# A change to a kernel

A Trainium2 kernel in raw Bass. Each change is traced through the code before it is run; then its result is given, and at the end why.

## The inputs

From the reference program:

~~~python
D_MODEL = 1024
BATCH = 1
SEQ = 256
DEPTH = 2
GRID_W = 64
HEAD_DIM = 64
N_HEADS_TOTAL = D_MODEL // HEAD_DIM
GROUP_HEADS = N_HEADS_TOTAL // 4
GROUP_KV_HEADS = GROUP_HEADS // 2
GQA_GROUP = GROUP_HEADS // GROUP_KV_HEADS
MIX_WIDTH = 4 * GROUP_HEADS * HEAD_DIM
ROPE_THETA = 10000.0
NORM_EPS = 1e-6
Q_BLOCK = 128
NEG_INF = -1e30
NA_WIN_ROWS = 8
NA_WIN_COLS = 16
MLA_Q_RANK = D_MODEL // 4
MLA_KV_RANK = D_MODEL // 8
MLA_NOPE = HEAD_DIM
MLA_ROPE = HEAD_DIM // 2
MLA_V = HEAD_DIM
SW_WINDOW = 128
D_FF = 2816
CONV_W = 3
SPLIT_SIZES = (
    GROUP_HEADS * HEAD_DIM, GROUP_HEADS * HEAD_DIM, GROUP_HEADS * HEAD_DIM,
    MLA_Q_RANK, MLA_KV_RANK, MLA_ROPE,
    GROUP_HEADS * HEAD_DIM, GROUP_KV_HEADS * HEAD_DIM, GROUP_KV_HEADS * HEAD_DIM,
    GROUP_HEADS * HEAD_DIM, GROUP_KV_HEADS * HEAD_DIM, GROUP_KV_HEADS * HEAD_DIM,
)
IN_COLS = sum(SPLIT_SIZES)
HEAD_DIM_2 = D_MODEL // 16
SB_HEADS = 6
ML_HEADS = 6
SG_GROUPS = 4
IN_WIDTH = sum(IN_SIZES)
def setup_inputs(seed=0):
    out = dict(first_inputs(seed))
    for name, value in second_inputs(seed + 1).items():
        if name != "x":
            out[name + "_2"] = value
    return out
def setup_inputs(seed=0):
    import zlib
    import numpy as np
    out = dict(_drawn_inputs(seed))
    spreads = {}
    factors = {'mla_q_gain': 2.866,
     'ax_q_gain': 3.139,
     'ax_k_gain': 3.065,
     'sw_sink': 8.0,
     'conv_b': 4.167,
     'norm1_g_2': 4.338,
     'sb_qn_g_2': 8.0,
     'sb_kn_g_2': 8.0,
     'ml_conv_b_2': 8.0,
     'ml_i_b_2': 64.0,
     'sg_vn_g_2': 8.0,
     'sg_b_2': 8.0,
     'out_g_2': 5.346,
     'norm2_g_2': 8.0}
    for name, (base, spread) in spreads.items():
        noise = np.random.default_rng([zlib.crc32(name.encode()), seed]).standard_normal(out[name].shape)
        drawn = base * np.exp(spread * noise) if base else spread * noise
        out[name] = jnp.asarray(drawn.astype(out[name].dtype))
    for name, factor in factors.items():
        out[name] = (out[name] * factor).astype(out[name].dtype)
    return out
~~~

## The kernel

This version passes the check below. Parts that the changes do not touch are left out, as marked.

~~~python
from contextlib import ExitStack
import numpy as np
import concourse.bass as bass
from concourse import mybir
F32 = mybir.dt.float32
F32R = mybir.dt.float32r
BF16 = mybir.dt.bfloat16
U32 = mybir.dt.uint32
ALU = mybir.AluOpType
ACT = mybir.ActivationFunctionType
AX = mybir.AxisListType.X
P = 128
T = 256
NT = T // P
D = 1024
KD = D // P
L = 2
HD = 64
# ... lines 19 to 35 left out
NSET = 16
PH = 8
TOPK = 16
NKEY = 128
def plan_of(sizes):
    plan, at = {}, 0
    for name, width in sizes:
        plan[name] = (at, width)
        at += width
    return plan, at
CONST, NCONST = plan_of([("ident", P), ("iota", P), ("tril_t", P), ("suffix", P), ("ones", P)])
CONST1, NCONST1 = plan_of([("mask_na", 2 * T), ("mask_sw", 2 * T), ("cos_full", 2 * 32), ("sin_full", 2 * 32),
                           ("cos_mla", 2 * 16), ("sin_mla", 2 * 16), ("cos_row", 2 * 16), ("sin_row", 2 * 16),
                           ("cos_col", 2 * 16), ("sin_col", 2 * 16)])
CONST2, NCONST2 = plan_of([("strict01", 2 * T), ("strict_big", 2 * T), ("causal_big", 2 * T),
                           ("pick", NH6 * P)])
def build(nc, a, out, dbg=None, blocks=(1, 2)):
# ... lines 53 to 68 stand in the diff
        row_loaded = [nc.alloc_semaphore(f"row_loaded{s}") for s in range(SLOTS)]
        semaphores = {}
        numbers_used = set()
        def S(name):
            if name not in semaphores:
                semaphores[name] = nc.alloc_semaphore(name)
                numbers_used.add(semaphores[name].num)
            return semaphores[name]
        def clear_all():
            nums = sorted(numbers_used)
            assert nums == list(range(nums[0], nums[-1] + 1)), nums
            nc.all_engine_barrier(sems_to_clear=range(nums[0], nums[-1] + 1))
        def view(ap, *dims, off=0):
            return bass.AP(ap.tensor, ap.offset + off, [list(ap.ap[0])] + [list(d) for d in dims])
        EXTRA_AT = ARENA_N - max(NCONST1, NCONST2)
        def const(name, *dims, parts=P, off=0):
            for plan, base in ((CONST, None), (CONST1, EXTRA_AT), (CONST2, EXTRA_AT)):
                if name in plan:
                    at, width = plan[name]
                    ap = CON[0:parts, at:at + width] if base is None else ARENA[0:parts, base + at:base + at + width]
# ... lines 89 to 95 stand in the diff
            ap = arena(at, n)
# ... lines 97 to 107 stand in the diff
            mm(out_ap, w_lo, x_hi, start=False, stop=False, skip_group_check=True)
            return mm(out_ap, w_hi, x_lo, start=False, stop=stop, skip_group_check=True)
        with nc.Block() as b:
            @b.sync
            def _(sp):
                sp.dma_start(CON[:, :], a["consts"][:, :]).then_inc(S("set_up_loaded"), 16)
                sp.dma_start(X[:, :, :], a["x"][0].rearrange("(t p) d -> p t d", p=P)
                             ).then_inc(S("set_up_loaded"), 16)
                sp.dma_start(GAINS[:, :, :, :], a["norm_gains"]).then_inc(S("set_up_loaded"), 16)
                sp.wait_ge(S("set_up_loaded"), 48)
            @b.vector
            def _(dve):
                nc.vector.memset(ZERO[:, :], 0.0)
                nc.vector.memset(HALF[:, :], -0.5)
        def pool_rstd(pool, ss, scale, n):
            nc.gpsimd.tensor_scalar(ss, ss, scale, EPS, ALU.mult, ALU.add)
            pool.drain()
            shape = [c for _, c in list(ss.ap)[1:]]
            h = view(HALF[:, 0:n], *([(shape[1], shape[0]), (1, shape[1])] if len(shape) == 2 else [(1, n)]))
            return nc.gpsimd.tensor_tensor(ss, ss, h, ALU.pow)
        def norm_to_ht(tag, l, which, xn_at, junk_at, extra_loads=None, raw=None):
            xn = shaped(xn_at, NT, D)
            junk = shaped(junk_at, NT, D)
            ss = STAT[:, 0:NT]
            def gain(k):
                return GAINS[:, which, l, k:k + 1]
            with nc.Block() as b:
                if extra_loads:
                    @b.sync
                    def _(sp):
                        extra_loads(sp)
                @b.scalar
                def _(act):
                    for t in range(NT):
                        nc.scalar.activation(junk[:, t, :], X[:, t, :], ACT.Square,
                                             accum_out=ss[:, t:t + 1]).then_inc(S(tag + "_squares"), 1)
                    for k in range(KD):
# ... lines 145 to 147 left out
                        nc.scalar.mul(HT_HI[:, k, :], bank[k][:, 0:T], gain(k)).then_inc(S(tag + "_hi"), 1)
                @b.gpsimd
                def _(pool):
                    for t in range(NT):
                        pool.wait_ge(S(tag + "_squares"), t + 1)
                        pool_rstd(pool, ss[:, t:t + 1], 1.0 / D, 1).then_inc(S(tag + "_rstd"), 1)
# ... lines 154 to 166 left out
                def _(pe):
                    turn_all(pe, tag, xn)
        def turn_all(pe, tag, src):
            for t in range(NT):
                pe.wait_ge(S(tag + "_xn"), t + 1)
                for k in range(KD):
                    last = nc.tensor.transpose(bank[k][:, t * P:(t + 1) * P], src[:, t, k * P:(k + 1) * P], ident)
                    if t == NT - 1:
                        last.then_inc(S(tag + "_turned"), 1)
        PIECES, PIECE_N = 8, 2 * 512
        UNITS, UNIT_N = 8, 2 * 512
# ... lines 178 to 182 left out
        def linear(tag, w_view, raw_at, unit_at, chunks, dst_of, preloaded=0, extra_loads=None, extra_dve=None):
# ... lines 184 to 191 left out
            def raw(n):
                q = n // 2
                at = raw_at + (q % PIECES) * PIECE_N + (n % 2) * 512
                return arena(at, chunks[n // KD][2])
            def empty(eng, copy, who, c):
                mine = [m for m, (cc, _) in enumerate(fills) if cc == c and ("act", "dve")[m % 2] == who]
                if mine:
                    eng.wait_ge(S(tag + "_used"), KD * (c + 1))
                for m in mine:
# ... lines 201 to 206 left out
                    copy(to, frm).then_inc(S(f"{tag}_taken_{who}"), 1)
            with nc.Block() as b:
                @b.sync
                def _(sp):
                    if extra_loads:
                        extra_loads(sp)
                    for q in range(preloaded, n_units // 2):
                        if q >= PIECES:
                            sp.wait_ge(S(tag + "_lo"), 2 * (q - PIECES) + 2)
                        linear_load(sp, tag, w_view, raw_at, chunks, q)
                @b.scalar
                def _(act):
                    for n in range(n_units):
# ... lines 220 to 224 left out
                        nc.scalar.copy(unit(n)[0], raw(n)).then_inc(S(tag + "_hi"), 1)
# ... lines 226 to 260 left out
        def add_normed(tag, m, gain, gain_sem, junk, last_x_store=None):
            ss = STAT[:, 0:NT]
            with nc.Block() as b:
                @b.scalar
                def _(act):
                    for t in range(NT):
                        nc.scalar.activation(junk[:, t, :], m[:, t, :], ACT.Square,
                                             accum_out=ss[:, t:t + 1]).then_inc(S(tag + "_squares"), 1)
                @b.gpsimd
                def _(pool):
                    pool.wait_ge(S(tag + "_squares"), NT)
                    pool_rstd(pool, ss, 1.0 / D, NT).then_inc(S(tag + "_rstd"), 1)
# ... lines 273 to 293 left out
        def first_layer(l):
            Z_AT = 0
            RING_AT = Z_AT + NT * IN1
            UNIT_AT = RING_AT + PIECES * PIECE_N
            at = UNIT_AT + UNITS * UNIT_N
            def take(n):
                nonlocal at
                at += n
                assert at <= EXTRA_AT, at
                return at - n
# ... lines 304 to 334 left out
            def early_loads(sp):
                for q in range(PIECES):
                    linear_load(sp, "in1", w_in, RING_AT, in_chunks, q)
                sp.dma_start(ARENA[:, EXTRA_AT:EXTRA_AT + NCONST1], a["consts1"][:, :]).then_inc(S("prep_params"), 16)
# ... lines 339 to 347 left out
                sp.dma_start(arena(bias_at, 4 * NT * T), a["rpb_rows"][l, :, :]).then_inc(S("rpb_loaded"), 16)
# ... lines 349 to 370 left out
            with nc.Block() as b:
                @b.sync
                def _(sp):
                    for q in range(PIECES):
                        linear_load(sp, "out1", w_out, RING_AT, out_chunks, q)
                @b.scalar
                def _(act):
                    junk = shaped(mixed_at + 1600, 256)
                    for t in range(NT):
                        nc.scalar.activation(junk, z[:, t, B_CQ:B_CQ + 256], ACT.Square,
                                             accum_out=ssB[:, t:t + 1])
                        act.drain()
                        nc.scalar.activation(junk[:, 0:128], z[:, t, B_CKV:B_CKV + 128], ACT.Square,
                                             accum_out=ssB[:, 2 + t:3 + t])
# ... lines 385 to 522 left out
            with nc.Block() as b:
                @b.tensor
                def _(pe):
# ... lines 526 to 535 left out
                    def turn(h):
# ... lines 537 to 562 left out
                def _(dve):
                    def scaled(h):
# ... lines 565 to 570 left out
                        sc = scale_of[kind]
                        if kind in ("na", "sw"):
                            add = bias[:, i, :, :] if kind == "na" else const("mask_sw", (T, NT), (1, T))
# ... lines 574 to 612 left out
                def _(pool):
                    for h in range(NHD):
                        pool.wait_ge(S("att_recip"), h + 1)
                        nc.gpsimd.tensor_scalar(p_sb[:, h % 3, 1, :], p_sb[:, h % 3, 1, :], sums[:, h, 1:2], None,
                                                ALU.mult).then_inc(S("att_probs_pool"), 1)
# ... lines 618 to 679 left out
            with nc.Block() as b:
# ... lines 681 to 726 left out
                def _(act):
# ... lines 728 to 749 left out
                    def gelu(s, j):
                        act.wait_ge(S("conv_ready"), j)
                        nc.scalar.activation(ge[s], cc[s][:, 0, :], ACT.Gelu_apprx_tanh).then_inc(S("gelu_ready"), 1)
# ... lines 753 to 828 left out
        def second_layer(l):
            at = 0
            def take(n):
                nonlocal at
                at += n
                assert at <= EXTRA_AT, at
                return at - n
            z = shaped(take(NT * Z2), NT, Z2)
            RING_AT = take(PIECES * PIECE_N)
            UNIT_AT = take(UNITS * UNIT_N)
# ... lines 839 to 891 left out
            with nc.Block() as b:
                @b.sync
                def _(sp):
                    for q in range(PIECES):
                        linear_load(sp, "out2", w_out, RING_AT, out_chunks, q)
# ... lines 897 to 936 left out
                def _(dve):
# ... lines 938 to 977 left out
                    for g in range(6):
                        dve.wait_ge(S("sb_hi"), g + 1)
                        tt(sb_lo[:, g, :], bank[g % 4][:, 0:T], sb_hi[:, g, :], ALU.subtract).then_inc(S("sb_lo"), 1)
# ... lines 981 to 1016 left out
            with nc.Block() as b:
                @b.tensor
                def _(pe):
# ... lines 1020 to 1024 left out
                    def sb_scores(h):
                        if h >= 2:
                            pe.wait_ge(S("sb_scaled"), h - 1)
                        rows = slice((h % 2) * HD, (h % 2 + 1) * HD)
                        scores(bank[h % 2], sb_hi[rows, h // 2, :], sb_lo[rows, h // 2, :],
                               sb_hi[rows, 3 + h // 2, :], sb_lo[rows, 3 + h // 2, :]).then_inc(S("sb_scores"), 1)
                    def ml_scores(h):
# ... lines 1032 to 1038 left out
                        rows = slice((h % 2) * HD, (h % 2 + 1) * HD)
                        scores(bank[h % 2], HT_HI[rows, h // 2, :], HT_LO[rows, h // 2, :],
                               HT_HI[rows, 3 + h // 2, :], HT_LO[rows, 3 + h // 2, :]).then_inc(S("ml_scores"), 1)
# ... lines 1042 to 1082 left out
                def _(dve):
# ... lines 1084 to 1092 left out
                    def softplus(h):
                        dve.wait_ge(S("sb_log"), h + 1)
                        stt(lg[h], zs[h], 0.0, lg[h], ALU.max, ALU.add).then_inc(S("sb_softplus"), 1)
# ... lines 1096 to 1106 left out
                    for h in range(NH6):
# ... lines 1108 to 1117 left out
                        tt(lg[h], two(bank[2 + h % 2]), zs[h], ALU.subtract).then_inc(S("sb_arg"), 1)
# ... lines 1119 to 1157 left out
                def _(act):
# ... lines 1159 to 1174 left out
                    for h in range(NH6):
# ... lines 1176 to 1178 left out
                        nc.scalar.activation(sb_wt[h % 2], lg[h], ACT.Exp, scale=-1.0).then_inc(S("sb_weight"), 1)
# ... lines 1180 to 1183 left out
            with nc.Block() as b:
# ... lines 1185 to 1187 left out
                def _(act):
                    for t in range(NT):
                        nc.scalar.activation(sq16[:, t, :], ycat[:, t, :], ACT.Square).then_inc(S("y_squares"), 1)
                    for k in range(KD):
                        act.wait_ge(S("y_turned"), k + 1)
                        nc.scalar.mul(HT_HI[:, k, :], bank[k][:, 0:T], gain(k)).then_inc(S("y_hi"), 1)
                @b.vector
                def _(dve):
# ... lines 1196 to 1207 left out
                    for k in range(KD):
                        dve.wait_ge(S("y_hi"), k + 1)
                        nc.vector.scalar_tensor_tensor(HT_LO[:, k, :], bank[k][:, 0:T], gain(k), HT_HI[:, k, :],
                                                       ALU.mult, ALU.subtract)
                @b.gpsimd
                def _(pool):
                    for t in range(NT):
                        pool.wait_ge(S("y_sums"), t + 1)
                        pool_rstd(pool, ss16[:, 16 * t:16 * t + 16], 1.0 / HD, 16).then_inc(S("y_rstd"), 1)
                @b.tensor
                def _(pe):
                    turn_all(pe, "y", ycat)
            m = shaped(xn_at, NT, D)
            def add_x(dve):
                dve.wait_ge(S("out2_taken_act"), 2)
                dve.drain()
                nc.vector.tensor_tensor(X[:, :, :], X[:, :, :], m[:, :, :], ALU.add)
            linear("out2", w_out, RING_AT, UNIT_AT, out_chunks,
                   lambda kind, t, n0, w: m[:, t, n0:n0 + w], preloaded=PIECES, extra_dve=add_x)
            peer(l)
            clear_all()
# ... lines 1229 to 1524 stand in the diff
            for semaphore in semaphores.values():
                nc.release_semaphore(semaphore)
            semaphores.clear()
        if 2 in blocks:
            with nc.Fori(0, L) as l:
                second_layer(l)
        with nc.Block() as b:
            @b.sync
            def _(sp):
                sp.dma_start(out[0].rearrange("(t p) d -> p t d", p=P), X[:, :, :]).then_inc(S("stored"), 16)
                sp.wait_ge(S("stored"), 16)
def constants():
    c = [np.zeros((P, n), np.float32) for n in (NCONST, NCONST1, NCONST2)]
    def put(name, value):
        for array, plan in zip(c, (CONST, CONST1, CONST2)):
            if name in plan:
                at, width = plan[name]
# ... lines 1542 to 1552 left out
    before = tok[:, :, None] < keys
# ... lines 1554 to 1570 left out
def lay_out(i):
# ... lines 1572 to 1586 left out
    rows = np.stack([window[:, :, 7 - q:11 - q] for q in range(4)], axis=2)
# ... lines 1588 to 1620 left out
~~~

## The check

Each version is built for the chip and then run in the instruction-level simulator with its race detector on. The run must end, and the outputs must be finite and agree with the reference within bounds. A version can fail by a data race, a semaphore race, a deadlock, NaN or inf, wrong values, a read of memory that it has not written, or a refusal by the build. The simulator fills memory that was never written with NaN and refuses most reads of bytes that still belong to an earlier tile.

## Change 1, to the kernel above

~~~diff
--- before.py
+++ after.py
@@ -53,16 +53,15 @@
     with ExitStack() as ctx:
         sb = lambda name, shape, dt=F32: ctx.enter_context(nc.sbuf_tensor(name, shape, dt))
         X = sb("X", [P, NT, D])
-        HT_HI = sb("HT_HI", [P, KD, T], F32R)
-        HT_LO = sb("HT_LO", [P, KD, T], F32R)
         CON = sb("CON", [P, NCONST])
         ZERO = sb("ZERO", [P, 512], BF16)
         STAT = sb("STAT", [P, 192])
         HALF = sb("HALF", [P, 64])
         GAINS = sb("GAINS", [P, 5, L, KD])
         ARENA_N = 45824
+        HT_AT = ARENA_N
         arena_bytes = -(-nc.sbuf_base // 32) * 32
-        ARENA = sb("ARENA", [P, ARENA_N])
+        ARENA = sb("ARENA", [P, ARENA_N + 2 * KD * T])
         part_tensors = {}
         bank = [ctx.enter_context(nc.psum_tensor(f"bank{i}", [P, 512], F32)) for i in range(8)]
         SLOTS = 12
@@ -89,7 +88,7 @@
                     return view(ap, *dims, off=off) if dims else ap
         ident = const("ident")
         def arena(at, n, parts=P):
-            assert at + n <= ARENA_N, (at, n)
+            assert at + n <= ARENA_N + 2 * KD * T, (at, n)
             return ARENA[0:parts, at:at + n]
         def shaped(at, *shape):
             n = int(np.prod(shape))
@@ -97,11 +96,13 @@
             strides = [int(np.prod(shape[i + 1:])) for i in range(len(shape))]
             return view(ap, *zip(strides, shape))
         def parts(at, n):
-            assert at + n <= ARENA_N, (at, n)
+            assert at + n <= ARENA_N + 2 * KD * T, (at, n)
             if (at, n) not in part_tensors:
                 part_tensors[at, n] = nc.alloc_sbuf_tensor_at(f"PARTS{at}_{n}", [P, n], F32R,
                                                               offset=arena_bytes + 4 * at)
             return part_tensors[at, n][:, :]
+        HT_HI = view(parts(HT_AT, KD * T), (T, KD), (1, T))
+        HT_LO = view(parts(HT_AT + KD * T, KD * T), (T, KD), (1, T))
         def mm3(out_ap, w_hi, w_lo, x_hi, x_lo, start, stop):
             mm = nc.tensor.matmul
             mm(out_ap, w_hi, x_hi, start=start, stop=False, skip_group_check=True)
@@ -1229,296 +1230,292 @@
         def peer(l):
             QUAD = 4
             NPICK = PH * TOPK
-            ROW_AT = 0
-            slot = [arena(ROW_AT + s * 2 * D, 2 * D) for s in range(SLOTS)]
+            units = [(t, h) for t in range(NT) for h in range(PH)]
+            rows = [(t, h * TOPK + k) for t, h in units for k in range(TOPK)]
+            NQ = len(rows) // QUAD
+            PER_UNIT = TOPK // QUAD
+            AHEAD = 2
+            table = a["uv_rows"]
+            slot = [arena(s * 2 * D, 2 * D) for s in range(SLOTS)]
             at = SLOTS * 2 * D
             def take(n):
                 nonlocal at
                 at += n
                 assert at <= ARENA_N, at
                 return at - n
-            HT = shaped(take(KD * T), KD, T)
+            HT = shaped(HT_AT, KD, T)
             q_ring = [shaped(take(2 * T), 2, T) for _ in range(2)]
             wq_at = take(4 * 1024)
             keys_at = take(NSET * NKEY)
             keysT = shaped(keys_at, PH, 2, NKEY)
-            sc = [shaped(take(4 * NKEY), 2, NT, NKEY) for _ in range(2)]
-            rest = shaped(take(4 * NKEY), 2, NT, NKEY)
-            sv = shaped(take(64), 2, NT, TOPK)
-            siu = shaped(take(64), 2, NT, TOPK).bitcast(U32)
-            si = [shaped(take(64), 2, NT, TOPK) for _ in range(2)]
-            best = shaped(take(2 * T), NT, T)
-            rest2 = shaped(take(2 * T), NT, T)
-            bv = shaped(take(32), NT, TOPK)
-            bpu = shaped(take(32), NT, TOPK).bitcast(U32)
-            ku = shaped(take(64), 2, NT, TOPK).bitcast(U32)
-            kf = [shaped(take(64), 2, NT, TOPK) for _ in range(2)]
-            eq = [shaped(take(1024), 2, NT * TOPK, TOPK) for _ in range(2)]
-            idx = shaped(take(2 * NT * (PH + 1) * TOPK), 2, NT, PH + 1, TOPK)
-            gate = shaped(take(T), NT, PH, TOPK)
-            pad = arena(take(16), 1)
+            sc = [shaped(take(4 * NKEY), 2, NT, NKEY) for _ in range(PH)]
+            rest = shaped(take(2 * NKEY), 2, NKEY)
+            sv = shaped(take(2 * TOPK), 2, TOPK)
+            siu = shaped(take(2 * TOPK), 2, TOPK).bitcast(U32)
+            si = shaped(take(2 * TOPK), 2, TOPK)
+            best = arena(take(T), T)
+            rest2 = arena(take(T), T)
+            bv = arena(take(TOPK), TOPK)
+            bpu = arena(take(TOPK), TOPK).bitcast(U32)
+            ku = shaped(take(2 * TOPK), 2, TOPK).bitcast(U32)
+            kf = shaped(take(2 * TOPK), 2, TOPK)
+            eq = shaped(take(2 * TOPK * TOPK), 2, TOPK, TOPK)
+            idx = shaped(take(2 * TOPK), 2, TOPK)
+            number = arena(take(TOPK), TOPK)
+            gate = shaped(take(T), NT, NPICK)
+            gate_sum = arena(take(len(units)), len(units))
             xn_at = take(NT * D)
             xn = shaped(xn_at, NT, D)
-            number = shaped(take(T), NT, NPICK)
             picked = shaped(take(T), NT, NPICK).bitcast(U32)
             dots = shaped(take(T), NT, NPICK)
             gelu_dots = shaped(take(T), NT, NPICK)
             diag = [arena(take(P), P) for _ in range(2 * QUAD)]
             base = arena(take(16), 1)
-            gain_row = arena(ROW_AT, D)
-            junk = shaped(ROW_AT + D, NT, D)
-            def load_wq(sp, c, s):
+            gain_row = arena(0, D)
+            junk = shaped(D, NT, D)
+            ss = STAT[:, 0:NT]
+            def load_wq(sp, c):
+                s = c % 4
                 sp.dma_start(arena(wq_at + s * 1024, 1024), a["wq_tiles"][l, c, :, :]).then_inc(S(f"wq_loaded{s}"), 16)
-            ss = STAT[:, 0:NT]
+            def loads_a_layer(i):
+                return 16 * len(range(i % SLOTS, len(rows), SLOTS))
             with nc.Block() as b:
                 @b.sync
                 def _(sp):
                     sp.dma_start(gain_row, a["norm2_g_2"][bass.ds(l, 1), :].broadcast_to([P, D])
                                  ).then_inc(S("peer_gain_loaded"), 16)
-                    for s in range(4):
-                        load_wq(sp, s, s)
+                    for c in range(4):
+                        load_wq(sp, c)
                     sp.dma_start(arena(keys_at, NSET * NKEY), a["keys_t"][l, :, :]).then_inc(S("keys_loaded"), 16)
                     sp.dma_start(base, a["layer_base"][l, :, :]).then_inc(S("base_loaded"), 16)
-                @b.scalar
-                def _(act):
-                    for t in range(NT):
-                        nc.scalar.activation(junk[:, t, :], X[:, t, :], ACT.Square,
-                                             accum_out=ss[:, t:t + 1]).then_inc(S("peer_squares"), 1)
-                    for k in range(0, KD, 2):
-                        act.wait_ge(S("peer_turned"), k + 1)
-                        nc.scalar.copy(HT[:, k, :], bank[k][:, 0:T])
+                    for c in range(4, NSET):
+                        sp.wait_ge(S("q_filled"), c // 2 - 1)
+                        load_wq(sp, c)
                 @b.gpsimd
                 def _(pool):
                     for t in range(NT):
                         pool.wait_ge(S("peer_squares"), t + 1)
                         pool_rstd(pool, ss[:, t:t + 1], 1.0 / D, 1).then_inc(S("peer_rstd"), 1)
-                @b.vector
-                def _(dve):
-                    dve.wait_ge(S("peer_gain_loaded"), 16)
-                    for t in range(NT):
-                        dve.wait_ge(S("peer_rstd"), t + 1)
-                        nc.vector.scalar_tensor_tensor(xn[:, t, :], X[:, t, :], ss[:, t:t + 1], gain_row,
-                                                       ALU.mult, ALU.mult).then_inc(S("peer_xn"), 1)
-                    for k in range(1, KD, 2):
-                        dve.wait_ge(S("peer_turned"), k + 1)
-                        nc.vector.tensor_copy(HT[:, k, :], bank[k][:, 0:T])
-                @b.tensor
-                def _(pe):
-                    turn_all(pe, "peer", xn)
-            with nc.Block() as b:
-                @b.sync
-                def _(sp):
-                    with sp.Fori(1, PH // 2) as it:
-                        for s in range(4):
-                            sp.wait_ge(S("q_filled"), it * 2 + (s // 2 - 1))
-                            load_wq(sp, it * 4 + s, s)
-                @b.tensor
-                def _(pe):
-                    pe.wait_ge(S("keys_loaded"), 16)
-                    def queries(s, turn, h):
-                        pe.wait_ge(S("q_taken"), h)
-                        for side in range(2):
-                            w = shaped(wq_at + (2 * s + side) * 1024, KD, P)
-                            pe.wait_ge(S(f"wq_loaded{2 * s + side}"), turn)
-                            for k in range(KD):
-                                last = nc.tensor.matmul(bank[s][:, side * T:(side + 1) * T], w[:, k, :], HT[:, k, :],
-                                                        start=(k == 0), stop=(k == KD - 1), skip_group_check=True)
-                        last.then_inc(S("q_filled"), 1)
-                    def score(s, h, h0):
-                        pe.wait_ge(S("q_taken"), h + 2)
-                        pe.wait_ge(S("sc_taken"), h)
-                        for side in range(2):
-                            for t in range(NT):
-                                last = nc.tensor.matmul(bank[2 + s][:, (2 * side + t) * P:(2 * side + t + 1) * P],
-                                                        q_ring[s][:, side, t * P:(t + 1) * P],
-                                                        keysT[:, h0, side, :], start=True, stop=True,
-                                                        skip_group_check=True)
-                        last.then_inc(S("sc_filled"), 1)
-                    queries(0, 16, 1)
-                    with pe.Fori(0, PH // 2 - 1) as it:
-                        queries(1, it * 16 + 16, it * 2 + 2)
-                        score(0, it * 2 + 1, it * 2)
-                        queries(0, it * 16 + 32, it * 2 + 3)
-                        score(1, it * 2 + 2, it * 2 + 1)
-                    queries(1, 8 * PH, PH)
-                    score(0, PH - 1, PH - 2)
-                    score(1, PH, PH - 1)
-                @b.scalar
-                def _(act):
-                    act.sem_inc(S("q_taken"), 2)
-                    act.sem_inc(S("sc_taken"), 2)
-                    def take_queries(s, n):
-                        act.wait_ge(S("q_filled"), n)
-                        nc.scalar.copy(q_ring[s], view(bank[s][:, :], (T, 2), (1, T))).then_inc(S("q_taken"), 1)
-                    def take_scores(s, n):
-                        act.wait_ge(S("sc_filled"), n)
-                        act.wait_ge(S("sc_free"), n)
-                        nc.scalar.copy(view(sc[s], (1, 4 * NKEY)), bank[2 + s][:, :]).then_inc(S("sc_taken"), 1)
-                    take_queries(0, 1)
-                    with act.Fori(0, PH // 2 - 1) as it:
-                        take_queries(1, it * 2 + 2)
-                        take_scores(0, it * 2 + 1)
-                        take_queries(0, it * 2 + 3)
-                        take_scores(1, it * 2 + 2)
-                    take_queries(1, PH)
-                    take_scores(0, PH - 1)
-                    take_scores(1, PH)
-                    act.wait_ge(S("gate_arg"), 1)
-                    nc.scalar.activation(view(gate, (1, NT * P)), view(gate, (1, NT * P)), ACT.Exp
-                                         ).then_inc(S("gate_exp"), 1)
-                @b.vector
-                def _(dve):
-                    v = nc.vector
-                    four = [(side, t) for side in range(2) for t in range(NT)]
-                    dve.sem_inc(S("sc_free"), 2)
-                    def sum_up(s, done, h1):
-                        dve.wait_ge(S("si_free"), done)
-                        for a_ in range(2):
-                            v.reduce_sum(view(idx[:, a_, :, h1, :], ((PH + 1) * TOPK, NT), (1, TOPK)),
-                                         view(eq[s][:, a_, :, :], (256, NT), (16, 16), (1, 16)), AX)
-                    v.memset(view(eq[1], (1, 1024)), 0.0)
-                    with dve.Fori(0, PH // 2) as it:
-                        for s in range(2):
-                            h = it * 2 + s
-                            dve.wait_ge(S("sc_taken"), it * 2 + (s + 3))
-                            v.memset(pad, 0.0)
-                            for a_, t in four:
-                                v.max(sv[:, a_, t, 0:8], sc[s][:, a_, t, :])
-                            dve.drain()
-                            for a_, t in four:
-                                v.max_index(siu[:, a_, t, 0:8], sv[:, a_, t, 0:8], sc[s][:, a_, t, :])
-                                v.match_replace(rest[:, a_, t, :], sv[:, a_, t, 0:8], sc[s][:, a_, t, :], -3e38)
-                            dve.drain()
-                            dve.sem_inc(S("sc_free"), 1)
-                            for a_, t in four:
-                                v.max(sv[:, a_, t, 8:16], rest[:, a_, t, :])
-                            dve.drain()
-                            for a_, t in four:
-                                v.max_index(siu[:, a_, t, 8:16], sv[:, a_, t, 8:16], rest[:, a_, t, :])
-                            for t in range(NT):
-                                v.tensor_tensor(view(best[:, t, 0:1], (16, 16), (1, 16)),
-                                                view(sv[:, 0, t, 0:1], (1, 16), (0, 16)),
-                                                view(sv[:, 1, t, 0:1], (0, 16), (1, 16)), ALU.add)
-                            dve.drain()
-                            dve.wait_ge(S("si_free"), it * 2 + (s + 1))
-                            v.tensor_copy(view(si[s], (1, 64)), view(siu, (1, 64)))
-                            for t in range(NT):
-                                v.max(bv[:, t, 0:8], best[:, t, :])
-                            dve.drain()
-                            for t in range(NT):
-                                v.max_index(bpu[:, t, 0:8], bv[:, t, 0:8], best[:, t, :])
-                                v.match_replace(rest2[:, t, :], bv[:, t, 0:8], best[:, t, :], -3e38)
-                            dve.drain()
-                            for t in range(NT):
-                                v.max(bv[:, t, 8:16], rest2[:, t, :])
-                            dve.drain()
-                            for t in range(NT):
-                                v.max_index(bpu[:, t, 8:16], bv[:, t, 8:16], rest2[:, t, :])
-                            v.tensor_tensor(view(gate[:, :, h, 0:1], (P, NT), (1, 16)), bv,
-                                            view(bv, (TOPK, NT), (0, 16)), ALU.subtract)
-                            dve.drain()
-                            flat = view(bpu, (1, 32))
-                            v.tensor_scalar(view(ku[:, 0, :, :], (1, 32)), flat, 4, None, ALU.logical_shift_right)
-                            v.tensor_scalar(view(ku[:, 1, :, :], (1, 32)), flat, 15, None, ALU.bitwise_and)
-                            dve.drain()
-                            v.tensor_copy(view(kf[s], (1, 64)), view(ku, (1, 64)))
-                            dve.drain()
-                            sum_up(1 - s, it * 2 + (s + 2), h)
-                            for a_ in range(2):
-                                last = v.tensor_tensor(eq[s][:, a_, :, :], view(kf[s][:, a_, :, :], (1, 32), (0, 16)),
-                                                       const("iota", (0, 32), (1, 16)), ALU.is_equal)
-                            last.then_inc(S("eq_ready"), 1)
-                    sum_up(1, PH + 2, PH)
-                    dve.drain()
-                    v.scalar_tensor_tensor(number, view(idx[:, 0, :, 1, 0:1], ((PH + 1) * TOPK, NT), (1, NPICK)),
-                                           float(NKEY), view(idx[:, 1, :, 1, 0:1], ((PH + 1) * TOPK, NT), (1, NPICK)),
-                                           ALU.mult, ALU.add)
-                    dve.wait_ge(S("base_loaded"), 16)
-                    dve.drain()
-                    v.tensor_scalar(picked, number, base, None, ALU.add).then_inc(S("picked_ready"), 1)
-                    dve.sem_inc(S("gate_arg"), 1)
-                    dve.wait_ge(S("gate_exp"), 1)
-                    gs = STAT[:, 0:16]
-                    g16 = view(gate, (16, 16), (1, 16))
-                    v.reduce_sum(gs, g16, AX)
-                    dve.drain()
-                    v.reciprocal(gs, gs)
-                    dve.drain()
-                    v.tensor_tensor(g16, g16, view(gs, (1, 16), (0, 16)), ALU.mult)
-                @b.gpsimd
-                def _(pool):
-                    pool.sem_inc(S("si_free"), 2)
-                    def times_numbers(s, n):
-                        pool.wait_ge(S("eq_ready"), n)
-                        for a_ in range(2):
-                            e = view(eq[s][:, a_, :, :], (256, NT), (16, 16), (1, 16))
-                            last = nc.gpsimd.tensor_tensor(e, e, view(si[s][:, a_, :, :], (TOPK, NT), (0, 16), (1, 16)),
-                                                           ALU.mult)
-                        last.then_inc(S("si_free"), 1)
-                    with pool.Fori(0, PH // 2) as it:
-                        times_numbers(0, it * 2 + 1)
-                        times_numbers(1, it * 2 + 2)
-            rows = [(t, h * TOPK + k) for h in range(PH) for t in range(NT) for k in range(TOPK)]
-            quads = [rows[q:q + QUAD] for q in range(0, len(rows), QUAD)]
-            table = a["uv_rows"]
-            def loads_a_layer(i):
-                return 16 * len(range(i % SLOTS, len(rows), SLOTS))
-            with nc.Block() as b:
-                @b.gpsimd
-                def _(pool):
-                    pool.wait_ge(S("picked_ready"), 1)
                     for i, (t, c) in enumerate(rows):
+                        if i % TOPK == 0:
+                            pool.wait_ge(S("picked_ready"), i // TOPK + 1)
                         if i >= SLOTS:
                             pool.wait_ge(S("row_used"), i - SLOTS + 1)
                         nc.gpsimd.indirect_dma_start(
                             out=slot[i % SLOTS], out_offset=None, in_=table[:, :],
                             in_offset=bass.IndirectOffsetOnAxis(ap=picked[:, t, c:c + 1], axis=0)
                         ).then_inc(row_loaded[i % SLOTS], 16)
+                @b.tensor
+                def _(pe):
+                    turn_all(pe, "peer", xn)
+                    def queries(h):
+                        s = h % 2
+                        if h >= 2:
+                            pe.wait_ge(S("q_taken"), h - 1)
+                        for side in range(2):
+                            w = shaped(wq_at + (2 * s + side) * 1024, KD, P)
+                            pe.wait_ge(S(f"wq_loaded{2 * s + side}"), 16 * (h // 2 + 1))
+                            for k in range(KD):
+                                if h == 0 and side == 0:
+                                    pe.wait_ge(S("peer_ht_" + ("act", "dve")[k % 2]), k // 2 + 1)
+                                last = nc.tensor.matmul(bank[4 + s][:, side * T:(side + 1) * T], w[:, k, :],
+                                                        HT[:, k, :], start=(k == 0), stop=(k == KD - 1),
+                                                        skip_group_check=True)
+                        last.then_inc(S("q_filled"), 1)
+                    def score(h):
+                        s = h % 2
+                        pe.wait_ge(S("q_taken"), h + 1)
+                        if h >= 2:
+                            pe.wait_ge(S("sc_taken"), h - 1)
+                        for side in range(2):
+                            for t in range(NT):
+                                last = nc.tensor.matmul(bank[6 + s][:, (2 * side + t) * P:(2 * side + t + 1) * P],
+                                                        q_ring[s][:, side, t * P:(t + 1) * P],
+                                                        keysT[:, h, side, :], start=True, stop=True,
+                                                        skip_group_check=True)
+                        last.then_inc(S("sc_filled"), 1)
+                    def add_rows(q):
+                        for i in range(q * QUAD, (q + 1) * QUAD):
+                            t, c = rows[i]
+                            pe.wait_ge(S("diagonal_ready"), i + 1)
+                            for n in range(2):
+                                last = nc.tensor.matmul(bank[2 * t + n][:, :], diag[i % (2 * QUAD)],
+                                                        slot[i % SLOTS][:, D + n * 512:D + (n + 1) * 512],
+                                                        start=(c == 0), stop=(c == NPICK - 1),
+                                                        skip_group_check=True)
+                            last.then_inc(S("row_used"), 1)
+                    queries(0)
+                    pe.wait_ge(S("keys_loaded"), 16)
+                    for h in range(1, 4):
+                        queries(h)
+                        score(h - 1)
+                    for h in range(4, PH):
+                        add_rows(h - 4)
+                        queries(h)
+                        score(h - 1)
+                    score(PH - 1)
+                    for q in range(PH - 4, NQ):
+                        add_rows(q)
+                @b.scalar
+                def _(act):
+                    def take_queries(h):
+                        act.wait_ge(S("q_filled"), h + 1)
+                        if h >= 2:
+                            act.wait_ge(S("sc_filled"), h - 1)
+                        nc.scalar.copy(q_ring[h % 2], view(bank[4 + h % 2][:, :], (T, 2), (1, T))
+                                       ).then_inc(S("q_taken"), 1)
+                    def take_scores(h):
+                        act.wait_ge(S("sc_filled"), h + 1)
+                        nc.scalar.copy(view(sc[h], (1, 4 * NKEY)), bank[6 + h % 2][:, :]).then_inc(S("sc_taken"), 1)
+                    def gate_exp(u):
+                        t, h = units[u]
+                        g = gate[:, t, h * TOPK:(h + 1) * TOPK]
+                        act.wait_ge(S("gate_arg"), u + 1)
+                        nc.scalar.activation(g, g, ACT.Exp, accum_out=gate_sum[:, u:u + 1]).then_inc(S("gate_exp"), 1)
+                    def gelu(q):
+                        t, c = rows[q * QUAD]
+                        act.wait_ge(S("dots_ready"), q + 1)
+                        nc.scalar.activation(gelu_dots[:, t, c:c + QUAD], dots[:, t, c:c + QUAD],
+                                             ACT.Gelu_apprx_tanh).then_inc(S("gelu_ready"), 1)
+                    for t in range(NT):
+                        nc.scalar.activation(junk[:, t, :], X[:, t, :], ACT.Square,
+                                             accum_out=ss[:, t:t + 1]).then_inc(S("peer_squares"), 1)
+                    for k in range(0, KD, 2):
+                        act.wait_ge(S("peer_turned"), k + 1)
+                        nc.scalar.copy(HT[:, k, :], bank[k][:, 0:T]).then_inc(S("peer_ht_act"), 1)
+                    take_queries(0)
+                    take_queries(1)
+                    take_scores(0)
+                    take_queries(2)
+                    take_scores(1)
+                    take_queries(3)
+                    take_scores(2)
+                    gate_exp(0)
+                    gate_exp(1)
+                    for q in range(NQ):
+                        gelu(q)
+                        if q + 4 < PH:
+                            take_queries(q + 4)
+                            take_scores(q + 3)
+                        if q + 4 == PH:
+                            take_scores(PH - 1)
+                        u = q // PER_UNIT + AHEAD
+                        if q % PER_UNIT == 2 and u < len(units):
+                            gate_exp(u)
                 @b.vector
                 def _(dve):
+                    v = nc.vector
+                    def first_choice(u):
+                        t, h = units[u]
+                        dve.wait_ge(S("sc_taken"), h + 1)
+                        for side in range(2):
+                            v.max(sv[:, side, 0:8], sc[h][:, side, t, :])
+                        dve.drain()
+                        for side in range(2):
+                            v.max_index(siu[:, side, 0:8], sv[:, side, 0:8], sc[h][:, side, t, :])
+                            v.match_replace(rest[:, side, :], sv[:, side, 0:8], sc[h][:, side, t, :], -3e38)
+                        dve.drain()
+                        for side in range(2):
+                            v.max(sv[:, side, 8:16], rest[:, side, :])
+                        dve.drain()
+                        for side in range(2):
+                            v.max_index(siu[:, side, 8:16], sv[:, side, 8:16], rest[:, side, :])
+                        v.tensor_tensor(view(best, (16, 16), (1, 16)), view(sv[:, 0, 0:1], (1, 16), (0, 16)),
+                                        view(sv[:, 1, 0:1], (0, 16), (1, 16)), ALU.add)
+                        dve.drain()
+                    def second_choice(u):
+                        t, h = units[u]
+                        v.max(bv[:, 0:8], best)
+                        v.tensor_copy(view(si, (1, 2 * TOPK)), view(siu, (1, 2 * TOPK)))
+                        dve.drain()
+                        v.max_index(bpu[:, 0:8], bv[:, 0:8], best)
+                        v.match_replace(rest2, bv[:, 0:8], best, -3e38)
+                        dve.drain()
+                        v.max(bv[:, 8:16], rest2)
+                        dve.drain()
+                        v.max_index(bpu[:, 8:16], bv[:, 8:16], rest2)
+                        v.tensor_scalar(gate[:, t, h * TOPK:(h + 1) * TOPK], bv, bv[:, 0:1], None, ALU.subtract
+                                        ).then_inc(S("gate_arg"), 1)
+                        dve.drain()
+                    def numbers(u):
+                        t, h = units[u]
+                        v.tensor_scalar(ku[:, 0, :], bpu, 4, None, ALU.logical_shift_right)
+                        v.tensor_scalar(ku[:, 1, :], bpu, 15, None, ALU.bitwise_and)
+                        dve.drain()
+                        v.tensor_copy(view(kf, (1, 2 * TOPK)), view(ku, (1, 2 * TOPK)))
+                        dve.drain()
+                        flat = view(eq, (TOPK, 2 * TOPK), (1, TOPK))
+                        v.tensor_tensor(flat, view(kf, (1, 2 * TOPK), (0, TOPK)),
+                                        const("iota", (0, 2 * TOPK), (1, TOPK)), ALU.is_equal)
+                        dve.drain()
+                        v.tensor_tensor(eq, eq, view(si, (TOPK, 2), (0, TOPK), (1, TOPK)), ALU.mult)
+                        dve.drain()
+                        v.reduce_sum(view(idx, (1, 2 * TOPK)), flat, AX)
+                        dve.drain()
+                        v.scalar_tensor_tensor(number, idx[:, 0, :], float(NKEY), idx[:, 1, :], ALU.mult, ALU.add)
+                        dve.wait_ge(S("base_loaded"), 16)
+                        dve.drain()
+                        v.tensor_scalar(picked[:, t, h * TOPK:(h + 1) * TOPK], number, base, None, ALU.add
+                                        ).then_inc(S("picked_ready"), 1)
+                    def normalise(u):
+                        t, h = units[u]
+                        g = gate[:, t, h * TOPK:(h + 1) * TOPK]
+                        dve.wait_ge(S("gate_exp"), u + 1)
+                        v.reciprocal(gate_sum[:, u:u + 1], gate_sum[:, u:u + 1])
+                        dve.drain()
+                        v.tensor_scalar(g, g, gate_sum[:, u:u + 1], None, ALU.mult)
+                        dve.drain()
                     def quad_dots(q):
-                        for j, (t, c) in enumerate(quads[q]):
-                            i = q * QUAD + j
+                        for i in range(q * QUAD, (q + 1) * QUAD):
+                            t, c = rows[i]
                             u = slot[i % SLOTS][:, 0:D]
                             dve.wait_ge(row_loaded[i % SLOTS], l * loads_a_layer(i) + 16 * (i // SLOTS + 1))
-                            last = nc.vector.tensor_tensor_reduce(u, u, xn[:, t, :], 1.0, 0.0, ALU.mult, ALU.add,
-                                                                  dots[:, t, c:c + 1])
+                            last = v.tensor_tensor_reduce(u, u, xn[:, t, :], 1.0, 0.0, ALU.mult, ALU.add,
+                                                          dots[:, t, c:c + 1])
                         last.then_inc(S("dots_ready"), 1)
                     def quad_diagonals(q):
+                        if q % PER_UNIT == 0:
+                            normalise(q // PER_UNIT)
                         dve.wait_ge(S("gelu_ready"), q + 1)
-                        for j, (t, c) in enumerate(quads[q]):
-                            i = q * QUAD + j
+                        for i in range(q * QUAD, (q + 1) * QUAD):
+                            t, c = rows[i]
                             if i >= 2 * QUAD:
                                 dve.wait_ge(S("row_used"), i - 2 * QUAD + 1)
-                            nc.vector.tensor_scalar(diag[i % (2 * QUAD)], ident, gelu_dots[:, t, c:c + 1],
-                                                    view(gate[:, t, 0, 0:1], (1, 1), off=c), ALU.mult, ALU.mult
-                                                    ).then_inc(S("diagonal_ready"), 1)
-                    for q in range(len(quads)):
+                            v.tensor_scalar(diag[i % (2 * QUAD)], ident, gelu_dots[:, t, c:c + 1],
+                                            gate[:, t, c:c + 1], ALU.mult, ALU.mult).then_inc(S("diagonal_ready"), 1)
+                    def add_out(t):
+                        dve.wait_ge(S("row_used"), (t + 1) * NPICK)
+                        for n in range(2):
+                            xx = X[:, t, n * 512:(n + 1) * 512]
+                            v.tensor_tensor(xx, xx, bank[2 * t + n][:, :], ALU.add)
+                    dve.wait_ge(S("peer_gain_loaded"), 16)
+                    for t in range(NT):
+                        dve.wait_ge(S("peer_rstd"), t + 1)
+                        v.scalar_tensor_tensor(xn[:, t, :], X[:, t, :], ss[:, t:t + 1], gain_row,
+                                               ALU.mult, ALU.mult).then_inc(S("peer_xn"), 1)
+                    for k in range(1, KD, 2):
+                        dve.wait_ge(S("peer_turned"), k + 1)
+                        v.tensor_copy(HT[:, k, :], bank[k][:, 0:T]).then_inc(S("peer_ht_dve"), 1)
+                    for u in range(AHEAD):
+                        first_choice(u)
+                        second_choice(u)
+                        numbers(u)
+                    for q in range(NQ):
                         quad_dots(q)
                         if q >= 1:
                             quad_diagonals(q - 1)
-                    quad_diagonals(len(quads) - 1)
-                    dve.wait_ge(S("row_used"), len(rows))
-                    for t in range(NT):
-                        for n in range(2):
-                            xx = X[:, t, n * 512:(n + 1) * 512]
-                            nc.vector.tensor_tensor(xx, xx, bank[2 * t + n][:, :], ALU.add)
-                @b.scalar
-                def _(act):
-                    for q in range(len(quads)):
-                        t, c = quads[q][0]
-                        act.wait_ge(S("dots_ready"), q + 1)
-                        nc.scalar.activation(gelu_dots[:, t, c:c + QUAD], dots[:, t, c:c + QUAD],
-                                             ACT.Gelu_apprx_tanh).then_inc(S("gelu_ready"), 1)
-                @b.tensor
-                def _(pe):
-                    for i, (t, c) in enumerate(rows):
-                        pe.wait_ge(S("diagonal_ready"), i + 1)
-                        for n in range(2):
-                            last = nc.tensor.matmul(bank[2 * t + n][:, :], diag[i % (2 * QUAD)],
-                                                    slot[i % SLOTS][:, D + n * 512:D + (n + 1) * 512],
-                                                    start=(c == 0), stop=(c == NPICK - 1), skip_group_check=True)
-                        last.then_inc(S("row_used"), 1)
+                        u = q // PER_UNIT + AHEAD
+                        if u < len(units):
+                            if q % PER_UNIT == 0:
+                                first_choice(u)
+                            if q % PER_UNIT == 1:
+                                second_choice(u)
+                            if q % PER_UNIT == 2:
+                                numbers(u)
+                        if q == NQ // NT + 1:
+                            add_out(0)
+                    quad_diagonals(NQ - 1)
+                    add_out(NT - 1)
         if 1 in blocks:
             with nc.Fori(0, L) as l:
                 first_layer(l)
~~~

### Trace

1. The diff, in order.
 - Hunk 1: `HT_HI`/`HT_LO` tensors go; `HT_AT = ARENA_N`; `ARENA` grows by `2 * KD * T` = 4096 words.
 - Hunks 2 and 3: the bounds in `arena` and `parts` are widened. `HT_HI`/`HT_LO` become F32R views over the arena tail.
 - Hunk 4, `peer` buffers: `HT` at `HT_AT`, eight `sc`, per-unit scratch, `gate_sum`.
 - Hunk 4, schedule: three blocks become one. Banks 0-7 take the transposes, 4/5 the queries, 6/7 the scores, 0-3 the row sums. Semaphores: `peer_ht_act`, `peer_ht_dve`, `q_filled`, `q_taken`, `sc_filled`, `sc_taken`, `gate_arg`, `gate_exp`, `picked_ready`, `dots_ready`, `gelu_ready`, `diagonal_ready`, `row_used`.
 - Rows are now ordered t, then h, then k.

2. Space in SBUF. The removed pair held 2·8·256·4 = 16384 bytes, and the arena grows by 16384. The total in bytes: X 8192, CON 2560, ZERO 1024, STAT 768, HALF 256, GAINS 320, ARENA 49920·4 = 199680, together 212800. The Trainium skill (SBUF) puts roughly 208 KiB = 212992 as usable. The total is what it was, and it fits.

3. Peer takes in words: slots 24576, q_ring to 25600, wq to 29696, keys to 31744, sc to 35840, rest to 36096, sv/siu/si to 36192, best/rest2 to 36704, bv/bpu to 36736, ku/kf to 36800, eq to 37312, idx to 37344, number to 37360, gate to 37616, gate_sum to 37632, xn to 39680, picked/dots/gelu_dots to 40448, diag to 41472, base to 41488. That is below 45824. `HT` ends at 45824 + 2048, inside the widened bound.

4. Does `HT` over `HT_HI` bytes collide with the out2 linear, which reads `HT_HI`? That linear is in its own `nc.Block()` and peer starts a later one. `clear_all()` with its barrier separates the layers. No overlap in time.

5. Weight ring. Chunk c = 4 waits `q_filled` ≥ 1, and slot 0 was read by queries(0). c = 6 waits 2; c = 15 waits 6, and its slot 3 held chunk 11 of h = 5, whose increment is the sixth. PE waits 16·(h//2+1): 16 for h = 0 and 1, 32 for h = 2, 64 for h = 7. All counts match.

6. `gain_row` (words 0-1023) and `junk` (1024-3071) lie under slots 0 and 1. Gathers begin after `picked_ready` ≥ 1, which DVE raises after its `xn` operations and several `dve.drain()`. The junk writes precede `peer_squares`, which GpSimd waited on. The slots are free by then.

7. PSUM hand-over from transposes to queries. `turn_all` writes `bank[k][:, t * P:(t + 1) * P]` for k = 0..7, so bank 4 holds the transposed chunk k = 4 and bank 5 holds k = 5. ScalarE drains the even ones in order 0, 2, 4, 6 with `nc.scalar.copy(HT[:, k, :], bank[k][:, 0:T]).then_inc(S("peer_ht_act"), 1)`. Bank 4's copy is therefore the third increment.

8. Which wait protects bank 4 before queries(0) writes it? With h = 0, s = 0, side = 0 the target is `bank[4 + s][:, side * T:(side + 1) * T]` = bank 4, columns 0-255. At k = 0 the wait is `pe.wait_ge(S("peer_ht_" + ("act", "dve")[k % 2]), k // 2 + 1)` = `peer_ht_act` ≥ 1, met when only k = 0 has been copied. The other wait is `wq_loaded0` ≥ 16, a DMA issued at block start. `q_taken` is skipped since h < 2. The matmul with start=True then overwrites the exact columns the k = 4 copy reads.

9. Could another chain order them? The k = 1 matmul waits `peer_ht_dve` ≥ 1, k = 2 waits `peer_ht_act` ≥ 2, k = 3 waits dve ≥ 2, and only k = 4 waits act ≥ 3. Four matmuls into bank 4 precede the wait that covers its reader. ScalarE's copy k = 4 waits `peer_turned` ≥ 5, a PE signal from before the queries, so it has no link to them. `keys_loaded` comes after queries(0). Nothing orders the read with the write. The Trainium skill (PSUM) states that a TensorE write and a ScalarE read of one bank and quadrant at once is a collision, and that colliding reads return wrong data.

10. The old code had an end of block between the HT copies and the queries, over banks 0 and 1. Its removal took the order away. Bank 5 is first written by queries(1), after queries(0) waited `peer_ht_dve` ≥ 4, so that one is covered. Banks 6 and 7 follow as well.

11. Deadlock check, early quads. ScalarE: queries 0, 1, scores 0, queries 2, scores 1, queries 3, scores 2, gate_exp 0 and 1, then gelu(0). PE: queries 0-3 with scores 0-2, then add_rows(0) needs the diagonals of quad 0. DVE makes these in trip 1; trip 0 needs first_choice(2), `sc_taken` ≥ 3, already met. ScalarE's take_queries(4) comes after gelu(0), so DVE trip 1 proceeds and PE follows. Trip 4: first_choice(3) needs `sc_taken` ≥ 4 from ScalarE's q = 0 trip; diagonals(3) need gelu(3), which precedes take_queries(7). No cycle there.

12. Row ring, middle trip q = 20: row 83 needs `row_used` ≥ 72, rows of quads 0-17, whose diagonals DVE issued by trip 18. Unit 5's numbers were finished at trip 14. `add_out(0)` at q = 33 needs 128 rows, quads 0-31, with diagonals issued by trip 32. The last add_out needs 256, after diagonals(63). All reachable.

13. Gate path: `gate_arg` u+1, `gate_exp` u+1 and normalise at trip 4u+1 agree; quads lie inside one unit, so the gelu slices of four are contiguous. Row order by t keeps c = 0 first and c = 127 last for each bank pair.

14. Ranking. The bank 4 conflict is found in the first peer call and exists on every schedule as unordered accesses, so the race detector is expected to stop there. Corrupted `HT` values would only follow from it. The forecast is a data race.

Verdict before the run: it fails with a data race (chance of passing: 4 in 100).

### Result

The version failed with a data race.

~~~text
PsumBankConflict: PSUM bank conflict (core 0): Activation READ(bank4) and the earlier PE WRITE(bank4) both use PSUM bank 4, partitions 0-31, and nothing orders them: the earlier instruction is PE instruction #4602 and engine Activation is only synchronized with PE instructions through #4597.
Prior Instruction I-6737 :  PE Matmult wait:S[peer_ht_dve]>=1 out=[dt.float32@bank4_set:[[512, 128], [1, 256]]] in=[dt.float32@ARENA_set+46080:[[49920, 128], [1, 256]], dt.float32@ARENA_set+25728:[[49920, 128], [1, 128]]] start_tensor_calc=False stop_tensor_calc=False tile_size=(128, 128) tile_position=(0, 0) 
Current Instruction I-7715 : ACT TensorCopy wait:S[peer_turned]>=5 out=[dt.float32@ARENA_set+46848:[[49920, 128], [1, 256]]] in=[dt.float32@bank4_set:[[512, 128], [1, 256]]]  update:S[peer_ht_act]++1
~~~

## Trying a fix

Steps 8 and 9 found this fault. The prior Matmult, with `peer_ht_dve` >= 1 and input 46080 = 45824 + 256, is k = 1 of `queries(0)`. The ScalarE copy to 46848 = 45824 + 1024 is k = 4. PE needs `peer_ht_act` >= 3 before bank 4.

~~~diff
--- before.py
+++ after.py
@@ -1345,4 +1345,5 @@
                                                         skip_group_check=True)
                             last.then_inc(S("row_used"), 1)
+                    pe.wait_ge(S("peer_ht_act"), 3)
                     queries(0)
                     pe.wait_ge(S("keys_loaded"), 16)
~~~

ScalarE raises `peer_ht_act` for k = 0, 2, 4, so a count of 3 puts bank 4's read before every query write. Those copies wait only for transposes already issued, so no cycle arises. The later waits for all eight copies already cover bank 5 before `queries(1)` and banks 6, 7 and 0-3 before their new writes. No space changes. A fault hidden later in the merged schedule is the remaining risk, judged small. Chance of passing: 88 in 100.

The patched version passed the check.

The run confirms that three ScalarE copies before `queries(0)` order the bank 4 hand-over, and that the merged block passes the whole check; the patched version was not run on a chip. It cures the fault. It gives up the overlap of the first four matmuls, which write bank 4, with the k = 4 copy that reads it. The k = 2 copy, which reads bank 2, comes earlier on ScalarE, so its overlap with the first two matmuls goes too. The per-chunk `peer_ht_act` waits at k = 0, 2 and 4 are now redundant there, while k = 6 still needs its count of 4.

## Why change 1 failed

The rule, from the Trainium skill (PSUM): engines must be ordered by bank and quadrant. Here a wait on `peer_ht_act` or `peer_ht_dve` for the matmul's operand chunk orders the `HT` data, and covers the last reader of the bank being written only if its count includes that reader's increment. Before the change, the end of a block stood between the copies and the queries and gave that order. A chip could raise the collision or copy overwritten data into `HT` (not run).

The trace in hindsight. Steps 8 and 9 decided it, and both hold. Step 3's layout agrees with the message, whose weight operand at 25728 is the wq start 25600 plus 128. Step 10's claim that bank 5 is covered holds through `peer_ht_dve` >= 4 at k = 7. The patched version keeps the unit schedule, slot ring and SBUF layout, so steps 2, 11, 12 and 13 stand as far as that check goes.

To carry over. When blocks are merged and a PSUM bank passes from one use to the next, check that the first new write is ordered after the bank's last old reader, by its own wait or by an earlier one on the same engine; a wait for the matmul's own operand chunk may be met earlier.
